# A change to a kernel

A Trainium2 kernel in Tile. Each change is traced through the code before it is run; then its result is given, and at the end why.

## The inputs

From the reference program:

~~~python
D_MODEL = 1024
BATCH = 1
SEQ = 512
DEPTH = 2
N_MIXERS = 2
N_A_LAYERS = (DEPTH + N_MIXERS - 1) // N_MIXERS
N_B_LAYERS = DEPTH // N_MIXERS
A_HEADS = D_MODEL // 128
A_DHEAD = D_MODEL // (2 * A_HEADS)
A_VDIM = 2 * A_DHEAD
Q_BLOCK = 128
R_HEADS = max(4, D_MODEL // 256)
R_DK = D_MODEL // R_HEADS
R_DV = 2 * R_DK
CHUNK = 128
D_FF = 4 * D_MODEL
PLE_DIM = 256
EPS = 1e-6
kernel_name = "hybrid_diffattn_retnet_sqrelu_ple"
_drawn_inputs = setup_inputs
def setup_inputs(seed: int = 0) -> dict:
    key = jax.random.key(seed)
    ks = jax.random.split(key, 24)
    f32 = jnp.float32
    def nrm(k, shape, scale):
        return jax.random.normal(k, shape, f32) * scale
    def gain(k, shape):
        return 1.0 + 0.02 * jax.random.normal(k, shape, f32)
    return {
        "x": nrm(ks[0], (BATCH, SEQ, D_MODEL), 1.0),
        "p": nrm(ks[1], (DEPTH, BATCH, SEQ, PLE_DIM), 1.0),
        "norm_mix": gain(ks[2], (DEPTH, D_MODEL)),
        "norm_mlp": gain(ks[3], (DEPTH, D_MODEL)),
        "norm_pe": gain(ks[4], (DEPTH, D_MODEL)),
        "a_w_qkv": nrm(ks[5], (N_A_LAYERS, D_MODEL, 3 * D_MODEL), D_MODEL ** -0.5),
        "a_w_o": nrm(ks[6], (N_A_LAYERS, A_HEADS * A_VDIM, D_MODEL), (A_HEADS * A_VDIM) ** -0.5),
        "a_g_q": gain(ks[7], (N_A_LAYERS, A_DHEAD)),
        "a_g_k": gain(ks[8], (N_A_LAYERS, A_DHEAD)),
        "a_lam_q1": nrm(ks[9], (N_A_LAYERS, A_DHEAD), 0.1),
        "a_lam_k1": nrm(ks[10], (N_A_LAYERS, A_DHEAD), 0.1),
        "a_lam_q2": nrm(ks[11], (N_A_LAYERS, A_DHEAD), 0.1),
        "a_lam_k2": nrm(ks[12], (N_A_LAYERS, A_DHEAD), 0.1),
        "a_g_sub": gain(ks[13], (N_A_LAYERS, A_VDIM)),
        "r_w_in": nrm(ks[14], (N_B_LAYERS, D_MODEL, 2 * R_HEADS * R_DK + 2 * R_HEADS * R_DV), D_MODEL ** -0.5),
        "r_w_out": nrm(ks[15], (N_B_LAYERS, R_HEADS * R_DV, D_MODEL), (R_HEADS * R_DV) ** -0.5),
        "r_g_gn": gain(ks[16], (N_B_LAYERS, R_DV)),
        "mlp_w1": nrm(ks[17], (DEPTH, D_MODEL, D_FF), D_MODEL ** -0.5),
        "mlp_w2": nrm(ks[18], (DEPTH, D_FF, D_MODEL), 0.5 * D_FF ** -0.5),
        "pe_w_up": nrm(ks[19], (DEPTH, PLE_DIM, D_MODEL), PLE_DIM ** -0.5),
        "pe_w_gate": nrm(ks[20], (DEPTH, D_MODEL, D_MODEL), D_MODEL ** -0.5),
    }
def setup_inputs(seed=0):
    import zlib
    import numpy as np
    out = dict(_drawn_inputs(seed))
    spreads = {}
    factors = {'norm_mlp': 4.381,
     'norm_pe': 64.0,
     'a_g_q': 3.969,
     'a_g_k': 4.388,
     'a_lam_q1': 4.81,
     'a_lam_k1': 8.0,
     'a_g_sub': 3.858,
     'r_g_gn': 58.29,
     'a_lam_q2': 8.0,
     'a_lam_k2': 8.0}
    for name, (base, spread) in spreads.items():
        noise = np.random.default_rng([zlib.crc32(name.encode()), seed]).standard_normal(out[name].shape)
        drawn = base * np.exp(spread * noise) if base else spread * noise
        out[name] = __import__('jax').numpy.asarray(drawn.astype(out[name].dtype))
    for name, factor in factors.items():
        out[name] = (out[name] * factor).astype(out[name].dtype)
    return out
~~~

## The kernel

This version passes the check below.

~~~python
import math
from contextlib import ExitStack
import numpy as np
import concourse.bass as bass
import concourse.tile as tile
from concourse import mybir
from concourse._compat import with_exitstack
F32 = mybir.dt.float32
F32R = mybir.dt.float32r
AF = mybir.ActivationFunctionType
ALU = mybir.AluOpType
AX = mybir.AxisListType
P = 128
T = 512
NT = T // P
D = 1024
KD = D // P
FF = 4096
PLE = 256
AH = 8
DH = 64
RH = 4
RDK = 256
RDV = 512
EPS = 1e-6
LAM_INIT = 0.8 - 0.6 * math.exp(-0.3 * 0)
MASK = 1e38
C_MIX, C_MLP, C_PE = 0, 16, 32
C_GQ, C_GK, C_GSUB, C_GGN, C_LAM = 48, 49, 50, 51, 55
N_SMALL = C_LAM + 256
class Weights:
    def __init__(self, tc, pool, order, ahead):
        self.tc, self.nc, self.pool, self.order, self.ahead = tc, tc.nc, pool, order, ahead
        self.made = []
        self.at = 0
        self.lo_engines = (self.nc.vector,)
        self.parts = 1
    def load(self):
        nc = self.nc
        i = len(self.made)
        src = self.order[i]
        raw = self.pool.tile([P, 1024], F32, name=f"raw{i}", tag="raw", bufs=RAW_BUFS)
        hi = self.pool.tile([P, 1024], F32R, name=f"wh{i}", tag="wh", bufs=W_BUFS)
        lo = self.pool.tile([P, 1024], F32R, name=f"wl{i}", tag="wl", bufs=W_BUFS)
        n = 1024 // self.parts
        for c in range(self.parts):
            s = slice(c * n, c * n + n)
            self.tc.keep_in_program_order(nc.sync.dma_start(out=raw[:, s], in_=src[:, s]))
            nc.scalar.copy(out=hi[:, s], in_=raw[:, s])
            m = n // len(self.lo_engines)
            for j, e in enumerate(self.lo_engines):
                r = slice(c * n + j * m, c * n + j * m + m)
                e.tensor_tensor(out=lo[:, r], in0=raw[:, r], in1=hi[:, r].bitcast(F32), op=ALU.subtract)
        self.made.append((hi, lo))
    def next(self):
        i = self.at
        self.at += 1
        while len(self.made) < min(i + 1 + self.ahead, len(self.order)):
            self.load()
        pair = self.made[i]
        self.made[i] = None
        return pair
RAW_BUFS = 2
W_BUFS = 5
SLOTS = 32
@with_exitstack
def decoder_trunk(ctx: ExitStack, tc, xT, pT, small, dist, decay, ident,
                  w_v, w_qk, w_o, w_up0, w1_0, w2_0, w_g0,
                  w_rv, w_rqk, w_rg, w_ro, w_up1, w1_1, w2_1, w_g1, out):
    nc = tc.nc
    gp = ctx.enter_context(tc.tile_pool(name="gp", bufs=1))
    pp = ctx.enter_context(tc.tile_pool(name="pp", bufs=1, space=bass.MemoryType.PSUM))
    def psum(tag, bufs, name):
        return pp.tile([P, T], F32, name=name, tag=tag, bufs=bufs)
    def ps_mm(name):
        return psum("mm", 3, name)
    def ps_s(name):
        return psum("s", 2, name)
    def ps_tr(name):
        return psum("tr", 2, name)
    def ps_av(name):
        return psum("av", 1, name)
    def load(out, in_):
        tc.keep_in_program_order(nc.sync.dma_start(out=out, in_=in_))
    def slot(name, dt=F32):
        return gp.tile([P, T], dt, name=name, tag="slot", bufs=SLOTS)
    def gate_order(up, g):
        return [up[0], up[1]] + [g[i] for i in range(8)]
    order = []
    order += [w_v[i] for i in range(4)]
    order += [w_qk[i] for i in range(8)]
    order += [w_v[i] for i in range(4, 8)]
    order += [w_qk[i] for i in range(8, 16)]
    order += [w_o[i] for i in range(8)]
    for c in range(4):
        order += [w1_0[8 * c + i] for i in range(8)]
        order += [w2_0[8 * c + i] for i in range(8)]
    order += gate_order(w_up0, w_g0)
    for h in range(RH):
        order += [w_rv[4 * h + i] for i in range(4)]
        order += [w_rqk[4 * h + i] for i in range(4)]
        order += [w_rg[4 * h + i] for i in range(4)]
        order += [w_ro[4 * h + i] for i in range(4)]
    for c in range(4):
        order += [w1_1[8 * c + i] for i in range(8)]
        order += [w2_1[8 * c + i] for i in range(8)]
    order += gate_order(w_up1, w_g1)
    W = Weights(tc, gp, order, W_BUFS - 1)
    def split_into(hi, lo, src, scale=None, lo_engine=None):
        e = lo_engine or nc.vector
        if scale is None:
            nc.scalar.copy(out=hi, in_=src)
            e.tensor_tensor(out=lo, in0=src, in1=hi.bitcast(F32), op=ALU.subtract)
        else:
            nc.scalar.activation(out=hi, in_=src, func=AF.Copy, scale=scale)
            nc.vector.scalar_tensor_tensor(
                out=lo, in0=src, scalar=scale, in1=hi.bitcast(F32), op0=ALU.mult, op1=ALU.subtract
            )
    def hilo(pool, name, src, shape=(P, T), tag=None, bufs=None, scale=None):
        tag = tag or name
        hi = pool.tile(list(shape), F32R, name=name + "h", tag=tag + "h", bufs=bufs)
        lo = pool.tile(list(shape), F32R, name=name + "l", tag=tag + "l", bufs=bufs)
        split_into(hi, lo, src, scale)
        return hi, lo
    def slots(name, src, scale=None, lo_engine=None):
        hi = slot(name + "h", F32R)
        lo = slot(name + "l", F32R)
        split_into(hi, lo, src, scale, lo_engine)
        return hi, lo
    def mm3(ps, a, b, start, stop):
        nc.tensor.matmul(ps, a[0], b[0], start=start, stop=False)
        nc.tensor.matmul(ps, a[0], b[1], start=False, stop=False)
        nc.tensor.matmul(ps, a[1], b[0], start=False, stop=stop)
    def cols(pair, *ix):
        return tuple(t[(slice(None), *ix)] for t in pair)
    def block(pair, k):
        return tuple(t.rearrange("p (a n) -> p a n", a=2)[:, k % 2, :] for t in pair)
    def token(pair, tt):
        return cols(pair, slice(tt * P, tt * P + P))
    def tiles(n, begin, unit, end, late=None):
        i = 0
        if late is not None:
            st = [begin(0), begin(1)]
            for j in range(2):
                for k in range(KD - 1):
                    unit(st[j], j, k)
                if j == 0:
                    late[0]()
            for j in range(2):
                unit(st[j], j, KD - 1)
            late[1]()
            for j in range(2):
                end(st[j], j)
            i = 2
        for j in range(i, n):
            s = begin(j)
            for k in range(KD):
                unit(s, j, k)
            end(s, j)
    def make_z(src, gain_col, k, make=slot):
        zh = make(f"zh{gain_col}_{k}", F32R)
        zl = make(f"zl{gain_col}_{k}", F32R)
        split_into(zh, zl, src, sm[:, gain_col + k : gain_col + k + 1])
        return zh, zl
    def squares(acc, src, k):
        if k == 0:
            nc.scalar.activation(out=acc, in_=src, func=AF.Square)
        else:
            sq = slot("sq")
            nc.scalar.activation(out=sq, in_=src, func=AF.Square)
            nc.gpsimd.tensor_tensor(out=acc, in0=acc, in1=sq, op=ALU.add)
    def inverse_rms(rs, ps, n):
        nc.scalar.activation(out=rs, in_=ps, func=AF.Sqrt, bias=eps, scale=1.0 / n)
        nc.vector.reciprocal(out=rs, in_=rs)
    def column_sums(ps, pair):
        nc.tensor.matmul(ps, ones_r, pair[0], start=True, stop=False)
        nc.tensor.matmul(ps, ones_r, pair[1], start=False, stop=True)
    def rs_rows(acc, name):
        rs = slot(name)
        st = {}
        def first():
            st["ps"] = ps_av(name + "p")
            column_sums(st["ps"], slots(name + "s", acc))
        def second():
            inverse_rms(rs, st["ps"], D)
        return (first, second), rs
    def rst_columns(acc, rst, name):
        ps = ps_tr(name)
        for tt in range(NT):
            nc.tensor.matmul(ps[:, tt : tt + 1], acc[:, tt * P : tt * P + P], ones[:, 0:1], start=True, stop=True)
        nc.vector.tensor_scalar(
            out=rst, in0=ps[:, 0:NT], scalar1=1.0 / D, scalar2=EPS, op0=ALU.mult, op1=ALU.add
        )
        nc.gpsimd.tensor_tensor(out=rst, in0=rst, in1=mhalf[:, 0:NT], op=ALU.pow)
    sm = gp.tile([P, N_SMALL], F32, name="sm")
    load(sm, small)
    eps = gp.tile([P, 1], F32, name="eps")
    nc.vector.memset(eps, EPS)
    ones = gp.tile([P, P], F32, name="ones")
    nc.vector.memset(ones, 1.0)
    ones_r = gp.tile([P, P], F32R, name="ones_r")
    nc.scalar.copy(out=ones_r, in_=ones)
    mhalf = gp.tile([P, 8], F32, name="mhalf")
    nc.vector.memset(mhalf, -0.5)
    acc = slot("acc_a")
    z = []
    W.parts = 2
    for k in range(KD):
        t = slot(f"xin{k}")
        load(t, xT[k])
        z.append(make_z(t, C_MIX, k))
        squares(acc, t, k)
        if k % 2 == 0:
            W.load()
            W.parts = 1
    with tc.tile_pool(name="at", bufs=1) as ap:
        rst = ap.tile([P, NT], F32, name="rst")
        v = {}
        def put_v(ps, b, tt):
            for j in range(2):
                v[2 * b + j, tt] = hilo(
                    ap, f"v{b}{tt}{j}", ps[:, j * 256 : j * 256 + 256], shape=(P, 256), tag="v", bufs=10,
                    scale=rst[:, tt : tt + 1],
                )
        pv = [ps_mm(f"pv{tt}") if tt < 3 else ps_av(f"pv{tt}") for tt in range(NT)]
        for k in range(KD):
            if k % 2 == 0:
                w = W.next()
            for tt in range(NT):
                mm3(pv[tt], token(z[k], tt), block(w, k), k == 0, k == KD - 1)
        rst_columns(acc, rst, "prst0")
        W.lo_engines = (nc.gpsimd, nc.vector)
        idn = ap.tile([P, P], F32, name="idn")
        load(idn, ident)
        dst = ap.tile([P, T], F32, name="dst")
        load(dst, dist)
        tc.keep_in_program_order(nc.scalar.preload_act_table_set("natural_log_exp_and_others"))
        lp = ap.tile([P, 2, DH], F32, name="lp")
        lamv = sm[:, C_LAM : C_LAM + 256].rearrange("p (a b d) -> p a b d", a=2, b=2)
        nc.vector.tensor_tensor(out=lp, in0=lamv[:, :, 0, :], in1=lamv[:, :, 1, :], op=ALU.mult)
        ls = ap.tile([P, 2], F32, name="ls")
        nc.vector.tensor_reduce(out=ls, in_=lp, axis=AX.X, op=ALU.add)
        nc.scalar.activation(out=ls, in_=ls, func=AF.Exp)
        nlam = ap.tile([P, 1], F32, name="nlam")
        nc.vector.tensor_tensor(out=nlam, in0=ls[:, 1:2], in1=ls[:, 0:1], op=ALU.subtract)
        nc.vector.tensor_scalar(out=nlam, in0=nlam, scalar1=-LAM_INIT, scalar2=None, op0=ALU.add)
        gq = ap.tile([P, 1], F32, name="gq")
        nc.vector.tensor_scalar(out=gq, in0=sm[:, C_GQ : C_GQ + 1], scalar1=-(DH ** -0.5), scalar2=None, op0=ALU.mult)
        gk = sm[:, C_GK : C_GK + 1]
        gs = ap.tile([P, 1], F32, name="gs")
        nc.vector.tensor_scalar(out=gs, in0=sm[:, C_GSUB : C_GSUB + 1], scalar1=1.0 - LAM_INIT, scalar2=None, op0=ALU.mult)
        for tt in range(NT):
            put_v(pv[tt], 0, tt)
        qkt, res, eT, po, oT = {}, {}, {}, {}, {}
        aT, bias, mn, su = {}, {}, {}, {}
        def norm_qk(ps, g, tt):
            sq = slot("qks")
            nc.scalar.activation(out=sq, in_=ps, func=AF.Square, scale=rst[:, tt : tt + 1])
            t = slot("qkt")
            nc.scalar.activation(out=t, in_=ps, func=AF.Copy, scale=rst[:, tt : tt + 1])
            r = ap.tile([P, 8], F32, name="qkr", tag="qkr", bufs=3)
            nc.vector.tensor_reduce(out=r, in_=sq.rearrange("p (a d) -> p a d", a=8), axis=AX.X, op=ALU.add)
            nc.vector.tensor_scalar(out=r, in0=r, scalar1=1.0 / DH, scalar2=EPS, op0=ALU.mult, op1=ALU.add)
            y = ap.tile([P, 8], F32, name="qky", tag="qky", bufs=3)
            nc.scalar.activation(out=y, in_=r, func=AF.Ln)
            nc.scalar.activation(out=y, in_=y, func=AF.Exp, scale=-0.5)
            u = ap.tile([P, 8], F32, name="qku", tag="qku", bufs=3)
            nc.vector.tensor_tensor(out=u, in0=y, in1=y, op=ALU.mult)
            nc.vector.tensor_tensor(out=u, in0=u, in1=r, op=ALU.mult)
            nc.vector.tensor_scalar(out=u, in0=u, scalar1=-0.5, scalar2=1.5, op0=ALU.mult, op1=ALU.add)
            nc.vector.tensor_tensor(out=r, in0=y, in1=u, op=ALU.mult)
            qkt[g, tt] = t, r
        def scale_qk(g, tt):
            t, r = qkt[g, tt]
            a = t.rearrange("p (a d) -> p a d", a=8)
            (
                nc.vector.tensor_tensor(
                    out=a, in0=a, in1=r.rearrange("p (a o) -> p a o", o=1).broadcast_to([P, 8, DH]), op=ALU.mult
                )
            )
        def turn_qk(g, tt):
            if tt == 0:
                for what in "qk":
                    for part in "hl":
                        res[g, what, part] = ap.tile(
                            [P, 2, T], F32R, name=f"{what}{part}{g}", tag=f"{what}{part}", bufs=2
                        )
            tf = qkt.pop((g, tt))[0]
            pt = ps_tr(f"ptqk{g}{tt}")
            for j in range(4):
                nc.tensor.transpose(pt[:, j * P : j * P + P], tf[:, j * P : j * P + P], idn)
            for n, (what, gain) in enumerate((("q", gq), ("k", gk))):
                split_into(
                    res[g, what, "h"][:, :, tt * P : tt * P + P],
                    res[g, what, "l"][:, :, tt * P : tt * P + P],
                    pt[:, 2 * n * P : 2 * n * P + 2 * P].rearrange("p (a n) -> p a n", a=2),
                    gain,
                )
        def scores(h, i):
            g, j = h // 2, h % 2
            q = (res[g, "q", "h"][:, j, :], res[g, "q", "l"][:, j, :])
            k = (res[g, "k", "h"][:, j, :], res[g, "k", "l"][:, j, :])
            if i == 0:
                bias[h] = ap.tile([P, T], F32, name="bias", tag="bias", bufs=2)
                nc.gpsimd.tensor_scalar(
                    out=bias[h], in0=dst, scalar1=2.0 ** (-8.0 * (h + 1) / AH), scalar2=0.0, op0=ALU.mult, op1=ALU.add
                )
                mn[h] = ap.tile([P, NT, 2], F32, name="mn", tag="mn", bufs=3)
                su[h] = ap.tile([P, NT, 2], F32, name="su", tag="su", bufs=3)
            n = P * (i + 1)
            es = (ap.tile([P, n], F32, name=f"e{i}", tag=f"e{i}", bufs=4), slot("es")[:, 0:n])
            pss = [ps_s(f"ps{h}{i}{c}") for c in range(2)]
            for m in range(3):
                for c in range(2):
                    rows = slice(DH * c, DH * c + DH)
                    a = q[1 if m == 2 else 0][rows, i * P : i * P + P]
                    b = k[1 if m == 1 else 0][rows, 0:n]
                    nc.tensor.matmul(pss[c][:, 0:n], a, b, start=m == 0, stop=m == 2)
            for c in range(2):
                nc.vector.tensor_tensor_reduce(
                    out=es[c], in0=pss[c][:, 0:n], in1=bias[h][:, T - n : T], op0=ALU.add, op1=ALU.min,
                    scale=1.0, scalar=3e38, accum_out=mn[h][:, i, c : c + 1],
                )
                nc.scalar.activation(
                    out=es[c], in_=es[c], func=AF.Exp, scale=-1.0, bias=mn[h][:, i, c : c + 1],
                    accum_out=su[h][:, i, c : c + 1],
                )
            nc.vector.reciprocal(out=su[h][:, i, :], in_=su[h][:, i, :])
            nc.vector.tensor_scalar(
                out=es[1], in0=es[1], scalar1=su[h][:, i, 1:2], scalar2=nlam, op0=ALU.mult, op1=ALU.mult
            )
            nc.vector.scalar_tensor_tensor(
                out=es[0], in0=es[0], scalar=su[h][:, i, 0:1], in1=es[1], op0=ALU.mult, op1=ALU.add
            )
            eT[h, i] = es[0]
        def turn_a(h, kt):
            n = T - kt * P
            pt = ps_tr(f"pt{h}{kt}")
            for i in range(kt, NT):
                nc.tensor.transpose(pt[:, (i - kt) * P : (i - kt + 1) * P], eT[h, i][:, kt * P : kt * P + P], idn)
            aT[h, kt] = hilo(ap, f"aT{kt}", pt[:, 0:n], shape=(P, n), bufs=1 if kt < 2 else 2)
        def values(h, kt):
            if kt == 0:
                po[h] = ps_s(f"po{h}") if h == AH - 1 else ps_av(f"po{h}")
            j = h % 2
            mm3(
                po[h][:, kt * P : T], cols(v[h // 2, kt], slice(j * P, j * P + P)), aT.pop((h, kt)),
                kt == 0, kt == NT - 1,
            )
            if kt == NT - 1:
                sq = slot("osq")
                nc.scalar.activation(out=sq, in_=po[h], func=AF.Square)
                po[h] = po[h], sq, slots(f"osq{h}", sq, lo_engine=getattr(nc, E_OSQ))
        def sub_norm(h):
            ps, sq, pair = po.pop(h)
            pn = ps_tr(f"pn{h}")
            column_sums(pn, pair)
            nc.scalar.activation(out=sq, in_=pn, func=AF.Ln, bias=eps, scale=1.0 / P)
            nc.scalar.activation(out=sq, in_=sq, func=AF.Exp, scale=-0.5)
            nc.vector.scalar_tensor_tensor(out=sq, in0=ps, scalar=gs, in1=sq, op0=ALU.mult, op1=ALU.mult)
            oT[h] = slots(f"oT{h}", sq)
        plan = []
        def place(pos, fn, *args):
            plan.append((pos, len(plan), fn, args))
        cur = {}
        def token_unit(what, b, tt, k):
            if tt == 0 and k == 0:
                cur["blk"] = [W.next() for _ in range(4)]
            if k == 0:
                cur[tt] = (ps_s if (what, b) == ("qk", 0) and tt < 2 else ps_mm)(f"p{what}{b}{tt}")
            mm3(cur[tt], token(z[k], tt), block(cur["blk"][k // 2], k), k == 0, k == KD - 1)
            if k == KD - 1:
                (put_v if what == "v" else norm_qk)(cur[tt], b, tt)
        pos = 0
        qk_at = {}
        for what, b in (("qk", 0), ("qk", 1), ("v", 1), ("qk", 2), ("qk", 3)):
            if what == "qk":
                qk_at[b] = pos
            for tt in range(NT):
                for k in range(KD):
                    p = tt * KD + k if tt < 2 else 2 * KD + 4 * (k // 2) + 2 * (tt % 2) + k % 2
                    place(pos + p, token_unit, what, b, tt, k)
            pos += NT * KD
        x, zn = [], []
        st = {"w": {}, "ps": {}}
        def out_unit(half, m, j):
            if (half, m // 2) not in st["w"]:
                st["w"][half, m // 2] = W.next()
            if j == 0:
                st["ps"][m] = ps_mm(f"po{half}{m}_") if half == 0 or m != 3 else ps_s(f"po{half}{m}_")
            o = (m % 2) * 512 + j * P
            ps = st["ps"][m]
            mm3(ps, cols(st["w"][half, m // 2], slice(o, o + P)), oT[4 * half + j], j == 0, j == 3)
            if j == 3:
                if half == 0:
                    t = slot(f"x{m}")
                    load(t, xT[m])
                    x.append(t)
                nc.vector.tensor_tensor(out=x[m], in0=x[m], in1=ps, op=ALU.add)
                if half == 1:
                    if m == 0:
                        st["acc"] = slot("acc_0")
                    zn.append(make_z(x[m], C_MLP, m))
                    squares(st["acc"], x[m], m)
        for m in range(KD):
            for j in range(4):
                place(pos, out_unit, 0, m, j)
                pos += 1
        for js in ((0, 1), (2,), (3,)):
            for m in range(4):
                for j in js:
                    place(pos, out_unit, 1, m, j)
                    pos += 1
        for m in range(4, KD):
            for j in range(4):
                place(pos, out_unit, 1, m, j)
                pos += 1
        for g in range(4):
            s = qk_at[g]
            for tt in range(NT):
                e = s + (7, 15, 30, 34)[tt]
                place(e + L_SCALE, scale_qk, g, tt)
                place(e + L_TURN, turn_qk, g, tt)
                for j in range(2):
                    place(e + L_S + 2 * j, scores, 2 * g + j, tt)
            t0 = s + NT * KD - 1 + L_T[g]
            for j in range(2):
                for kt in range(NT):
                    tp = t0 + L_HEAD[g] * j + L_KT[g] * kt
                    place(tp, turn_a, 2 * g + j, kt)
                    place(tp + L_AV[g], values, 2 * g + j, kt)
                place(tp + L_AV[g] + L_N, sub_norm, 2 * g + j)
        for _, _, fn, args in sorted(plan, key=lambda s: s[:2]):
            fn(*args)
        z, acc = zn, st["acc"]
        W.lo_engines = (nc.vector,)
    def mlp(z, acc, layer):
        late, rs = rs_rows(acc, f"rsm{layer}")
        nacc = None
        zn = []
        with tc.tile_pool(name=f"mlp{layer}", bufs=1) as mp:
            for c in range(4):
                hs = []
                def begin(f):
                    return W.next(), ps_mm(f"ph{layer}{c}{f}")
                def unit(s, f, k):
                    mm3(s[1], cols(s[0], slice(k * P, k * P + P)), z[k], k == 0, k == KD - 1)
                def end(s, f):
                    t = mp.tile([P, T], F32, name="ht", tag="ht", bufs=3)
                    nc.vector.scalar_tensor_tensor(out=t, in0=s[1], scalar=0.0, in1=rs, op0=ALU.max, op1=ALU.mult)
                    nc.scalar.activation(out=t, in_=t, func=AF.Square)
                    hs.append(hilo(mp, "h", t, bufs=12))
                tiles(8, begin, unit, end, late if c == 0 else None)
                for m in range(KD):
                    w = W.next()
                    ps = ps_mm(f"py{layer}{c}{m}")
                    for f in range(8):
                        mm3(ps, cols(w, slice(f * P, f * P + P)), hs[f], f == 0, f == 7)
                    nc.vector.tensor_tensor(out=x[m], in0=x[m], in1=ps, op=ALU.add)
                    if c == 3:
                        if m == 0:
                            nacc = slot(f"acc_p{layer}")
                        zn.append(make_z(x[m], C_PE + 8 * layer, m))
                        squares(nacc, x[m], m)
        return zn, nacc
    z, acc = mlp(z, acc, 0)
    def gated_embedding(z, acc, layer, last, make=slot):
        late, rs = rs_rows(acc, f"rsp{layer}")
        st = {"acc": None}
        zn = []
        with tc.tile_pool(name=f"gate{layer}", bufs=1) as ap:
            p32 = ap.tile([P, 2, T], F32, name="p32")
            load(p32, pT[layer])
            p = [hilo(ap, f"p{j}", p32[:, j, :]) for j in range(2)]
            wu = [W.next() for _ in range(2)]
            def begin(m):
                pu = ps_tr(f"pu{layer}{m}")
                for j in range(2):
                    o = (m % 4) * 256 + j * P
                    mm3(pu, cols(wu[m // 4], slice(o, o + P)), p[j], j == 0, j == 1)
                return W.next(), ps_mm(f"pg{layer}{m}"), pu
            def parts(m):
                return 2 if last and m == KD - 1 else 1
            def unit(s, m, k):
                n = T // parts(m)
                for c in range(parts(m)):
                    if parts(m) == 1:
                        mm3(s[1], cols(s[0], slice(k * P, k * P + P)), z[k], k == 0, k == KD - 1)
            def end(s, m):
                w, pg, pu = s
                n = T // parts(m)
                for c in range(parts(m)):
                    r = slice(c * n, c * n + n)
                    if parts(m) > 1:
                        for k in range(KD):
                            mm3(pg[:, r], cols(w, slice(k * P, k * P + P)), cols(z[k], r), k == 0, k == KD - 1)
                    t = ap.tile([P, T], F32, name="gt", tag="gt", bufs=3)
                    nc.vector.tensor_tensor(out=t[:, r], in0=pg[:, r], in1=rs[:, r], op=ALU.mult)
                    nc.scalar.activation(out=t[:, r], in_=t[:, r], func=AF.Sigmoid)
                    nc.vector.tensor_tensor(out=t[:, r], in0=pu[:, r], in1=t[:, r], op=ALU.mult)
                    nc.vector.tensor_tensor(out=x[m][:, r], in0=x[m][:, r], in1=t[:, r], op=ALU.add)
                    if last:
                        nc.sync.dma_start(out=out[m][:, r], in_=x[m][:, r])
                if not last:
                    if m == 0:
                        st["acc"] = slot(f"acc_m{layer}")
                    zn.append(make_z(x[m], C_MIX + 8, m, make))
                    squares(st["acc"], x[m], m)
            tiles(KD, begin, unit, end, late)
        return zn, st["acc"]
    with tc.tile_pool(name="zp", bufs=1) as zp:
        def zslot(name, dt):
            return zp.tile([P, T], dt, name=name, tag="z", bufs=16)
        z, acc = gated_embedding(z, acc, 0, False, zslot)
        late, rs = rs_rows(acc, "rsr")
        zn = []
        with tc.tile_pool(name="ret", bufs=1) as ap:
            rst = ap.tile([P, NT], F32, name="rst1")
            def late_first():
                rst_columns(acc, rst, "prst1")
                late[0]()
            for h in range(RH):
                dec = ap.tile([P, T], F32, name="dec", tag="dec", bufs=2)
                load(dec, decay[h])
                blk = [W.next() for _ in range(4)]
                v = []
                def begin(tt):
                    return ps_mm(f"rv{h}{tt}")
                def unit(ps, tt, k):
                    mm3(ps, token(z[k], tt), block(blk[k // 2], k), k == 0, k == KD - 1)
                def end(ps, tt):
                    v.append(hilo(ap, "rv", ps, bufs=5, scale=rst[:, tt : tt + 1]))
                tiles(NT, begin, unit, end, (late_first, late[1]) if h == 0 else None)
                qk = []
                for n in range(4):
                    w = W.next()
                    ps = ps_mm(f"rqk{h}{n}")
                    for k in range(KD):
                        mm3(ps, cols(w, slice(k * P, k * P + P)), z[k], k == 0, k == KD - 1)
                    t = ap.tile([P, T], F32, name="rt", tag="rt", bufs=4)
                    nc.vector.tensor_tensor(out=t, in0=ps, in1=rs, op=ALU.mult)
                    qk.append(slots("rqk", t))
                sc = []
                for jt in range(NT):
                    n = T - jt * P
                    ps = ps_s(f"rs{h}{jt}")
                    for dt in range(2):
                        mm3(
                            ps[:, 0:n], cols(qk[2 + dt], slice(jt * P, jt * P + P)), cols(qk[dt], slice(jt * P, T)),
                            dt == 0, dt == 1,
                        )
                    t = ap.tile([P, T], F32, name="rt", tag="rt", bufs=4)
                    nc.vector.tensor_tensor(out=t[:, 0:n], in0=ps[:, 0:n], in1=dec[:, 0:n], op=ALU.mult)
                    sc.append(hilo(ap, f"sc{jt}", t[:, 0:n], shape=(P, n), bufs=1))
                os_ = []
                oacc = slot("oacc")
                for et in range(4):
                    ps = ps_tr(f"ro{h}{et}")
                    for jt in range(NT):
                        mm3(ps[:, jt * P : T], cols(v[jt], slice(et * P, et * P + P)), sc[jt], jt == 0, jt == NT - 1)
                    o = slot("ro")
                    nc.scalar.copy(out=o, in_=ps)
                    squares(oacc, ps, et)
                    os_.append(o)
                go = []
                ro = slot("ror")
                ohl = slots("oacc", oacc)
                ts = []
                def gated(et):
                    o = os_[et]
                    nc.vector.scalar_tensor_tensor(
                        out=o, in0=o, scalar=sm[:, C_GGN + et : C_GGN + et + 1], in1=ro, op0=ALU.mult, op1=ALU.mult
                    )
                    nc.gpsimd.tensor_tensor(out=o, in0=o, in1=ts[et], op=ALU.mult)
                    go.append(slots("go", o))
                for et in range(4):
                    w = W.next()
                    ps = ps_mm(f"rg{h}{et}")
                    for k in range(KD):
                        mm3(ps, cols(w, slice(k * P, k * P + P)), z[k], k == 0, k == KD - 1)
                        if (et, k) == (1, 1):
                            pn = ps_av(f"rn{h}")
                            column_sums(pn, ohl)
                            inverse_rms(ro, pn, RDV)
                    t = ap.tile([P, T], F32, name="rt", tag="rt", bufs=4)
                    nc.vector.tensor_tensor(out=t, in0=ps, in1=rs, op=ALU.mult)
                    nc.scalar.activation(out=t, in_=t, func=AF.Silu)
                    ts.append(t)
                    if et > 0:
                        gated(et - 1)
                gated(3)
                pss, ws = {}, {}
                def out_unit(m, j):
                    if m % 2 == 0 and j == 0:
                        ws[m // 2] = W.next()
                    if j == 0:
                        pss[m] = ps_s(f"rx{h}{m}") if m in (3, 4) else ps_mm(f"rx{h}{m}")
                    o = (m % 2) * 512 + j * P
                    mm3(pss[m], cols(ws[m // 2], slice(o, o + P)), go[j], j == 0, j == 3)
                    if j == 3:
                        nc.vector.tensor_tensor(out=x[m], in0=x[m], in1=pss[m], op=ALU.add)
                        if h == RH - 1:
                            if m == 0:
                                pss["acc"] = slot("acc_1")
                            zn.append(make_z(x[m], C_MLP + 8, m))
                            squares(pss["acc"], x[m], m)
                for js in (range(3), range(3, 4)):
                    for m in range(4):
                        for j in js:
                            out_unit(m, j)
                for m in range(4, KD):
                    for j in range(4):
                        out_unit(m, j)
            z, acc = zn, pss["acc"]
    z, acc = mlp(z, acc, 1)
    gated_embedding(z, acc, 1, True)
L_SCALE = 3
L_TURN = 6
L_S = 11
L_T = (21, 21, 21, 19)
L_HEAD = (16, 16, 16, 2)
L_KT = (3, 3, 3, 3)
L_AV = (5, 5, 5, 4)
L_N = 4
E_OSQ = "vector"
def _moving(w):
    n = w.shape[1] // 512
    return w.reshape(4, 2, P, n, 512).transpose(3, 0, 2, 1, 4).reshape(4 * n, P, 1024)
def _still(w, m):
    k = w.shape[0] // P
    n = w.shape[1] // P
    return w.reshape(k, P, n // m, m, P).transpose(2, 1, 3, 0, 4).reshape(n // m, P, m * k * P)
def _layout(a):
    a = {k: np.asarray(v) for k, v in a.items()}
    f = {}
    x = a["x"][0]
    f["xT"] = x.T.reshape(KD, P, T)
    f["pT"] = a["p"][:, 0].transpose(0, 2, 1).reshape(2, 2, P, T).transpose(0, 2, 1, 3)
    def col(v):
        return v.reshape(-1, P).T
    lam = np.concatenate([a[n][0] for n in ("a_lam_q1", "a_lam_k1", "a_lam_q2", "a_lam_k2")])
    f["small"] = np.concatenate(
        [col(a["norm_mix"]), col(a["norm_mlp"]), col(a["norm_pe"]), col(np.tile(a["a_g_q"][0], 2)),
         col(np.tile(a["a_g_k"][0], 2)), col(a["a_g_sub"][0]), col(a["r_g_gn"][0]),
         np.broadcast_to(lam, (P, 256))], axis=1)
    rel = np.arange(P)[:, None] - (np.arange(T)[None, :] - (T - P))
    f["dist"] = np.where(rel >= 0, rel, MASK).astype(np.float32)
    gamma = 1.0 - 2.0 ** (-5.0 - np.arange(RH))
    fwd = np.arange(T)[None, :] - np.arange(P)[:, None]
    f["decay"] = np.where(
        fwd >= 0, np.exp(np.maximum(fwd, 0)[None] * np.log(gamma)[:, None, None]) * RDK ** -0.5, 0.0
    ).astype(np.float32)
    f["ident"] = np.eye(P, dtype=np.float32)
    wq = a["a_w_qkv"][0]
    f["w_v"] = _moving(wq[:, 2 * D :])
    f["w_qk"] = _moving(
        np.concatenate([wq[:, o + 256 * g : o + 256 * g + 256] for g in range(4) for o in (0, D)], axis=1))
    f["w_o"] = np.concatenate([_still(a["a_w_o"][0][512 * i : 512 * i + 512], 2) for i in range(2)])
    for i in range(2):
        f[f"w_up{i}"] = _still(a["pe_w_up"][i], 4)
        w1, w2 = a["mlp_w1"][i], a["mlp_w2"][i]
        f[f"w1_{i}"] = _still(w1, 1)
        f[f"w2_{i}"] = np.concatenate([_still(w2[1024 * c : 1024 * c + 1024], 1) for c in range(4)])
        f[f"w_g{i}"] = _still(a["pe_w_gate"][i], 1)
    wr = a["r_w_in"][0]
    f["w_rv"] = _moving(wr[:, 2 * D : 4 * D])
    f["w_rqk"] = np.concatenate(
        [_still(wr[:, o + RDK * h : o + RDK * h + RDK], 1) for h in range(RH) for o in (0, D)])
    f["w_rg"] = _still(wr[:, 4 * D :], 1)
    f["w_ro"] = np.concatenate([_still(a["r_w_out"][0][512 * h : 512 * h + 512], 2) for h in range(RH)])
    return f
_ORDER = ["xT", "pT", "small", "dist", "decay", "ident", "w_v", "w_qk", "w_o", "w_up0", "w1_0", "w2_0", "w_g0",
          "w_rv", "w_rqk", "w_rg", "w_ro", "w_up1", "w1_1", "w2_1", "w_g1"]
def kernel(**inputs):
    import concourse.bacc as bacc
    from concourse.bass_utils import run_bass_kernel_spmd
    nc = bacc.Bacc("TRN2", target_bir_lowering=False, num_devices=1)
    laid = _layout(inputs)
    arrays, args = {}, []
    for name in _ORDER:
        a = np.ascontiguousarray(laid[name])
        arrays[f"in_{name}"] = a
        args.append(nc.dram_tensor(f"in_{name}", a.shape, mybir.dt.from_np(a.dtype), kind="ExternalInput").ap())
    out = nc.dram_tensor("out_xT", (KD, P, T), F32, kind="ExternalOutput").ap()
    with tile.TileContext(nc) as tc:
        decoder_trunk(tc, *args, out)
    r = run_bass_kernel_spmd(nc, [arrays], core_ids=[0])
    got = r.results[0]["out_xT"]
    return np.ascontiguousarray(got.reshape(D, T).T).reshape(1, T, D)
~~~

## The check

Each version is built for the chip and then run in the instruction-level simulator with its race detector on. The run must end, and the outputs must be finite and agree with the reference within bounds. A version can fail by a data race, a semaphore race, a deadlock, NaN or inf, wrong values, a read of memory that it has not written, or a refusal by the build. The simulator fills memory that was never written with NaN and refuses most reads of bytes that still belong to an earlier tile. Tile gives a tile its slot at its first write; tiles of one tag take their slots in the order in which the code first writes them, while other ready work may be reordered; a deadlock over slots is found when the kernel is built.

## Change 1, to the kernel above

~~~diff
--- before.py
+++ after.py
@@ -46,7 +46,10 @@
         for c in range(self.parts):
             s = slice(c * n, c * n + n)
             self.tc.keep_in_program_order(nc.sync.dma_start(out=raw[:, s], in_=src[:, s]))
-            nc.scalar.copy(out=hi[:, s], in_=raw[:, s])
+            if i == 0:
+                nc.vector.tensor_copy(out=hi[:, s], in_=raw[:, s])
+            else:
+                nc.scalar.copy(out=hi[:, s], in_=raw[:, s])
             m = n // len(self.lo_engines)
             for j, e in enumerate(self.lo_engines):
                 r = slice(c * n + j * m, c * n + j * m + m)
@@ -137,14 +140,14 @@
         return tuple(t.rearrange("p (a n) -> p a n", a=2)[:, k % 2, :] for t in pair)
     def token(pair, tt):
         return cols(pair, slice(tt * P, tt * P + P))
-    def tiles(n, begin, unit, end, late=None):
+    def tiles(n, begin, unit, end, late=None, late_at=0):
         i = 0
         if late is not None:
             st = [begin(0), begin(1)]
             for j in range(2):
                 for k in range(KD - 1):
                     unit(st[j], j, k)
-                if j == 0:
+                if j == late_at:
                     late[0]()
             for j in range(2):
                 unit(st[j], j, KD - 1)
@@ -434,6 +437,10 @@
             fn(*args)
         z, acc = zn, st["acc"]
         W.lo_engines = (nc.vector,)
+    def embedding(pl, layer):
+        p32 = pl.tile([P, 2, T], F32, name=f"p32_{layer}", tag="p32")
+        load(p32, pT[layer])
+        return [hilo(pl, f"p{layer}{j}", p32[:, j, :], tag=f"p{j}") for j in range(2)]
     def mlp(z, acc, layer):
         late, rs = rs_rows(acc, f"rsm{layer}")
         nacc = None
@@ -463,35 +470,30 @@
                         zn.append(make_z(x[m], C_PE + 8 * layer, m))
                         squares(nacc, x[m], m)
         return zn, nacc
-    z, acc = mlp(z, acc, 0)
-    def gated_embedding(z, acc, layer, last, make=slot):
+    def gated_embedding(z, acc, p, layer, last, make=slot):
         late, rs = rs_rows(acc, f"rsp{layer}")
         st = {"acc": None}
         zn = []
         with tc.tile_pool(name=f"gate{layer}", bufs=1) as ap:
-            p32 = ap.tile([P, 2, T], F32, name="p32")
-            load(p32, pT[layer])
-            p = [hilo(ap, f"p{j}", p32[:, j, :]) for j in range(2)]
             wu = [W.next() for _ in range(2)]
             def begin(m):
                 pu = ps_tr(f"pu{layer}{m}")
                 for j in range(2):
                     o = (m % 4) * 256 + j * P
                     mm3(pu, cols(wu[m // 4], slice(o, o + P)), p[j], j == 0, j == 1)
-                return W.next(), ps_mm(f"pg{layer}{m}"), pu
-            def parts(m):
-                return 2 if last and m == KD - 1 else 1
+                return W.next(), ps_mm(f"pg{layer}{m}") if whole(m) else None, pu
+            def whole(m):
+                return not last or m < KD - 1
             def unit(s, m, k):
-                n = T // parts(m)
-                for c in range(parts(m)):
-                    if parts(m) == 1:
-                        mm3(s[1], cols(s[0], slice(k * P, k * P + P)), z[k], k == 0, k == KD - 1)
+                if whole(m):
+                    mm3(s[1], cols(s[0], slice(k * P, k * P + P)), z[k], k == 0, k == KD - 1)
             def end(s, m):
                 w, pg, pu = s
-                n = T // parts(m)
-                for c in range(parts(m)):
-                    r = slice(c * n, c * n + n)
-                    if parts(m) > 1:
+                n = T if whole(m) else T // 2
+                for c in range(0, T, n):
+                    r = slice(c, c + n)
+                    if not whole(m):
+                        pg = ps_mm(f"pg{layer}{m}{c}")
                         for k in range(KD):
                             mm3(pg[:, r], cols(w, slice(k * P, k * P + P)), cols(z[k], r), k == 0, k == KD - 1)
                     t = ap.tile([P, T], F32, name="gt", tag="gt", bufs=3)
@@ -511,7 +513,10 @@
     with tc.tile_pool(name="zp", bufs=1) as zp:
         def zslot(name, dt):
             return zp.tile([P, T], dt, name=name, tag="z", bufs=16)
-        z, acc = gated_embedding(z, acc, 0, False, zslot)
+        with tc.tile_pool(name="pl0", bufs=1) as pl:
+            p = embedding(pl, 0)
+            z, acc = mlp(z, acc, 0)
+            z, acc = gated_embedding(z, acc, p, 0, False, zslot)
         late, rs = rs_rows(acc, "rsr")
         zn = []
         with tc.tile_pool(name="ret", bufs=1) as ap:
@@ -530,7 +535,7 @@
                     mm3(ps, token(z[k], tt), block(blk[k // 2], k), k == 0, k == KD - 1)
                 def end(ps, tt):
                     v.append(hilo(ap, "rv", ps, bufs=5, scale=rst[:, tt : tt + 1]))
-                tiles(NT, begin, unit, end, (late_first, late[1]) if h == 0 else None)
+                tiles(NT, begin, unit, end, (late_first, late[1]) if h == 0 else None, late_at=1)
                 qk = []
                 for n in range(4):
                     w = W.next()
@@ -612,8 +617,10 @@
                     for j in range(4):
                         out_unit(m, j)
             z, acc = zn, pss["acc"]
-    z, acc = mlp(z, acc, 1)
-    gated_embedding(z, acc, 1, True)
+    with tc.tile_pool(name="pl1", bufs=1) as pl:
+        p = embedding(pl, 1)
+        z, acc = mlp(z, acc, 1)
+        gated_embedding(z, acc, p, 1, True)
 L_SCALE = 3
 L_TURN = 6
 L_S = 11
~~~

### Trace

**Step 1. The hunks in order.**
- `Weights.load`: for `i == 0`, `hi` is written by `nc.vector.tensor_copy` and no longer by ScalarE. Tags `raw`, `wh`, `wl`.
- `tiles`: new argument `late_at=0` chooses after which `j` `late[0]()` runs.
- New `embedding(pl, layer)`: tag `p32`, and tags `p0h`, `p0l`, `p1h`, `p1l`, in a pool given by the caller.
- `gated_embedding`: takes `p`; `parts` becomes `whole`; the last tile of layer 1 takes a `mm` PSUM tile per half.
- The first `mlp` call moves inside `zp`, and inside a new pool `pl0`.
- The retention `tiles` call passes `late_at=1`.
- Layer 1 is wrapped in `pl1`.

**Step 2. The first weight's copy.** With `W.parts = 2` at `i == 0`, c=0 writes `hi[:, 0:512]` and c=1 writes `hi[:, 512:1024]`. Input F32 in SBUF, output F32R in SBUF, both legal on VectorE, which already writes F32R in `lo`. Does `lo` still match? `in1=hi[:, r].bitcast(F32)` reads the rounded value just written, so raw = hi + lo holds whichever engine rounded. The read after write on the same engine needs a wait; Tile tracks it by tile access. For `i >= 1` nothing moves. Harmless.

**Step 3. `late_at`.** mlp and gate keep 0, so `late[0]()` still runs after j=0. In retention at h=0, k=0..6 run for tile 0, then for tile 1, then `late_first` runs `rst_columns` and `late[0]()`. Then k=7 for both, then `late[1]()`, then `end`. Does anything read `rst` or `rs` first? Outside their own making, `rst` is read only in `end` through `scale=rst[:, tt : tt + 1]`, and `rs` only at the `rt` products after `tiles`. Both have writers by then. For h=1..3 `late` is None and `late_at` is unused. The `tr` tile of `prst1` and the `av` tile from `late[0]` have no unfinished holder that depends on later work. Order is sound.

**Step 4. The last gate tile.** `return W.next(), ps_mm(...) if whole(m) else None, pu` parses as a tuple of three. For layer 1, m=7: `unit` does nothing for k=0..7, and `end` loops c=0 and c=256 with n=256. Each trip takes its own `mm` tile and runs 8 `mm3` over `pg[:, r]`, start at k=0. Tag `mm` has 3 banks; tile m=6 is released after its multiply with `rs`, so there is no slot cycle. The columns read by `in0=pg[:, r]` are exactly those written. `pu` was filled whole in `begin`. For m<7, c takes only 0 and `r` is 0:512, as before. The output halves cover 0:256 and 256:512.

**Step 5. Embedding names and order.** `p32_0` is written by `load(p32, pT[layer])`, shape [128,2,512] against `pT[0]` of the same shape. `hilo` then fills two pairs with distinct tags, so bufs=1 suffices. `begin` reads `p[j]`, written before the mlp. Can the load, kept in program order on the sync queue, wait on `at` memory that needs a later weight? All `w_o` weights were taken by `W.next()` in `out_unit` before this line, so the loads that the `at` work needs stand earlier on the queue. No cycle there.

**Step 6. How much SBUF is live in the first mlp?** Pools open together are now `gp`, `zp`, `pl0`, `mlp0`. Bytes per partition, padded to 32:
- `gp`: slot 32·2048 = 65536; raw 2·4096 = 8192; wh and wl 10·4096 = 40960; sm 311·4 = 1244, padded 1248; eps 32; ones 512; ones_r 512; mhalf 32. Total 117024.
- `zp`: 16·2048 = 32768.
- `pl0`: p32 4096, four halves 4·2048 = 8192. Total 12288.
- `mlp0`: ht 3·2048 = 6144; hh and hl 24·2048 = 49152. Total 55296.

Sum: 117024 + 32768 = 149792; + 12288 = 162080; + 55296 = 217376.

The Trainium skill's SBUF page gives 224 KiB active less 16 KiB descriptor scratch, about 208 KiB, i.e. 212992. The sum is 4384 over.

**Step 7. Is that limit credible against the passing code?** The old peak is `gp` with `at`. `at` holds rst 32, idn 512, dst 2048, lp 512, ls, nlam, gq, gs 128, v 20480, qkr/qky/qku 288, the q and k halves 8·4096 = 32768, bias 4096, mn and su 192, e0..e3 4·5120 = 20480, and aT 4096 + 3072 + 4096 + 2048 = 13312. That is 94848; with `gp`, 211872. It fits in 212992 with 1120 bytes left, so the total method does not overcount a version that builds. The old mlp stood at 117024 + 55296 = 172320, since `zp` was opened after it.

**Step 8. Could `zp` cost nothing during the mlp?** Its `z` tiles are first written in `gated_embedding`, after `mlp0` closes. But `with tc.tile_pool(name="zp", bufs=1) as zp:` encloses both calls, and a pool's 16 slots of tag `z` belong to its open span. First write picks a slot within the pool. Whether the builder would lend unused pool space to an inner pool is not shown by any printed line; nested pools are taken as disjoint here.

**Step 9. Other phases.** `gate0`: 162080 + 6144 = 168224. `ret`: `pl0` is closed; 149792 + rst1 32 + dec 4096 + rv 20480 + rt 8192 + sc 10240 = 192832. Layer 1 mlp, with `zp` closed: 117024 + 12288 + 55296 = 184608. Only the first mlp is too big.

**Step 10. Weighing.** Arithmetic, PSUM use and ordering hold in every changed place. The space total in the first mlp exceeds the partition by 4384 bytes, and this is met while building, on every schedule. The forecast is a refusal for lack of SBUF; the remaining doubt is whether the pool reservation is lazier than assumed.

Verdict before the run: the build refuses it (chance of passing: 13 in 100).

### Result

The version was refused by the build.

~~~text
ValueError: Not enough space for pool "mlp0" with 54 kb per partition, max_allocated=0 in MemoryType.SB. There was 49.5625 kb per partition left
  Pool allocated at kernel.py:448
  line 693, in kernel: decoder_trunk(tc, *args, out)
~~~

## Trying a fix

Step 6 found this fault. The `mlp0` request of 54 kb is its 55296 bytes; the 49.5625 kb left is what remains with `gp`, `zp` and `pl0` open. A repair must open `zp` after the first `mlp` while `pl0` stays open across it.

~~~diff
--- before.py
+++ after.py
@@ -511,11 +511,11 @@
             tiles(KD, begin, unit, end, late)
         return zn, st["acc"]
+    pl = ctx.enter_context(tc.tile_pool(name="pl0", bufs=1))
+    p = embedding(pl, 0)
+    z, acc = mlp(z, acc, 0)
     with tc.tile_pool(name="zp", bufs=1) as zp:
         def zslot(name, dt):
             return zp.tile([P, T], dt, name=name, tag="z", bufs=16)
-        with tc.tile_pool(name="pl0", bufs=1) as pl:
-            p = embedding(pl, 0)
-            z, acc = mlp(z, acc, 0)
-            z, acc = gated_embedding(z, acc, p, 0, False, zslot)
+        z, acc = gated_embedding(z, acc, p, 0, False, zslot)
         late, rs = rs_rows(acc, "rsr")
         zn = []
~~~

Without `zp`, the first mlp totals 184608 bytes. The price is that `pl0` now stays open to the end: `ret` rises from 192832 to 205120 and the layer 1 mlp from 184608 to 196896, all below 212992 with room for small padding. The embedding is still loaded before each mlp. What remains is the risk of a fault that the refusal hid, such as the VectorE copy or the split last gate tile, and both look sound. Chance of passing: 89 in 100.

The patched version passed the check.

The run confirms that the pools fit and the check passes; the patched version was not run on a chip. The patch cures the fault but gives up 12288 bytes per partition through `ret` and later, since `pl0` closes only with `ctx`. "A repair must open `zp` after the first `mlp`" is too strong: a smaller `mlp0`, with fewer `h` buffers, could also fit. No run tested the VectorE copy or the split gate tile alone.

## Why change 1 failed

The rule, from the message, is that a pool is refused when its full size exceeds what the open pools leave, even where an open pool has no tile written yet. Before the change neither `zp` nor `pl0` was open during the first mlp. By the same count either one alone would still have fitted (205088 bytes with `zp`, 184608 with `pl0`); the two together do not.

On a chip. The build refuses this version, so no program exists and nothing reaches a chip.

The trace in hindsight. The forecast was right, by the right cause. Step 6 decided it, and its total for `mlp0` is exact.

Step 6's "The sum is 4384 over" is false, and step 10 repeats "by 4384 bytes". The message gives 54 − 49.5625 kb = 4544 bytes, 160 more; the message does not say where those bytes go.

Step 8 rested on a guess, "nested pools are taken as disjoint here"; the refusal settles that doubt, since 50752 bytes left agrees with `zp` and `pl0` both being charged. Step 7's 211872 for `gp` with `at` recounts correctly, but its "with 1120 bytes left" uses the same 212992 limit and is not confirmed, since the message leaves 160 bytes less than that limit gives. The patched version keeps the edits that steps 2 to 4 cleared, and still loads each embedding before its mlp.

To carry over. When a change alters which pools are open together, or how large one of them is, add up the full `bufs` sizes of every pool open at that moment, including one whose tiles are first written only later.
